# A change to a kernel

A Trainium2 kernel in Tile for eight cores. Each change is traced through the code before it is run; then its result is given, and at the end why.

## The inputs

From the reference program:

~~~python
D_MODEL = 2048
BATCH = 1
SEQ = 256
DEPTH = 2
D_FF = 4 * D_MODEL
NORM_EPS = 1e-6
MLA_HEADS = 8
MLA_Q_RANK = 512
MLA_KV_RANK = 512
MLA_NOPE_DIM = 128
MLA_ROPE_DIM = 64
MLA_V_DIM = 128
ROPE_THETA = 10000.0
Q_BLOCK = 128
MOBA_HEADS = 8
MOBA_HEAD_DIM = 128
MOBA_BLOCK = 256
MOBA_TOPK = 3
MOBA_Q_CHUNK = 16
DIL_WINDOWS = (128, 512, 2048)
DIL_RATES = (1, 4, 16)
N_DIL = 3
DIL_HEADS_PER_GROUP = 4
DIL_HEAD_DIM = 128
SWA_Q_HEADS = 16
SWA_KV_HEADS = 2
SWA_HEAD_DIM = 64
SWA_WINDOW = 128
BAND = 128
EVEN_IN = MLA_Q_RANK + MLA_KV_RANK + MLA_ROPE_DIM + 3 * MOBA_HEADS * MOBA_HEAD_DIM
EVEN_OUT = MLA_HEADS * MLA_V_DIM + MOBA_HEADS * MOBA_HEAD_DIM
ODD_IN = 3 * N_DIL * DIL_HEADS_PER_GROUP * DIL_HEAD_DIM + (SWA_Q_HEADS + 2 * SWA_KV_HEADS) * SWA_HEAD_DIM
ODD_OUT = DIL_HEADS_PER_GROUP * DIL_HEAD_DIM + SWA_Q_HEADS * SWA_HEAD_DIM
kernel_name = "hybrid_mla_moba_dilated_swa_trunk"
_drawn_inputs = setup_float32
def setup_float32(seed: int = 0) -> dict:
    key = jax.random.key(0)
    ks = jax.random.split(key, 15)
    n_even = (DEPTH + 1) // 2
    n_odd = DEPTH // 2
    f32 = jnp.float32
    def w(k, shape, fan_in):
        return jax.random.normal(k, shape, f32) * fan_in ** -0.5
    def gain(k, shape):
        return 1.0 + 0.05 * jax.random.normal(k, shape, f32)
    return {
        "x": jax.random.normal(ks[0], (BATCH, SEQ, D_MODEL), f32),
        "attn_norm": gain(ks[1], (DEPTH, D_MODEL)),
        "mlp_norm": gain(ks[2], (DEPTH, D_MODEL)),
        "w_up": w(ks[3], (DEPTH, D_MODEL, D_FF), D_MODEL),
        "w_down": w(ks[4], (DEPTH, D_FF, D_MODEL), D_FF),
        "ev_w_in": w(ks[5], (n_even, D_MODEL, EVEN_IN), D_MODEL),
        "ev_q_norm": gain(ks[6], (n_even, MLA_Q_RANK)),
        "ev_w_uq": w(ks[7], (n_even, MLA_Q_RANK, MLA_HEADS * (MLA_NOPE_DIM + MLA_ROPE_DIM)), MLA_Q_RANK),
        "ev_kv_norm": gain(ks[8], (n_even, MLA_KV_RANK)),
        "ev_w_ukv": w(ks[9], (n_even, MLA_KV_RANK, MLA_HEADS * (MLA_NOPE_DIM + MLA_V_DIM)), MLA_KV_RANK),
        "ev_w_out": w(ks[10], (n_even, EVEN_OUT, D_MODEL), EVEN_OUT),
        "od_w_in": w(ks[11], (n_odd, D_MODEL, ODD_IN), D_MODEL),
        "od_sinks": 0.5 * jax.random.normal(ks[12], (n_odd, SWA_Q_HEADS), f32),
        "od_w_out": w(ks[13], (n_odd, ODD_OUT, D_MODEL), ODD_OUT),
        "final_norm": gain(ks[14], (D_MODEL,)),
    }
def setup_float32(seed=0):
    import zlib
    import numpy as np
    out = dict(_drawn_inputs(seed))
    spreads = {}
    factors = {'ev_q_norm': 8.0, 'ev_kv_norm': 5.621, 'od_sinks': 10.608}
    for name, (base, spread) in spreads.items():
        noise = np.random.default_rng([zlib.crc32(name.encode()), seed]).standard_normal(out[name].shape)
        drawn = base * np.exp(spread * noise) if base else spread * noise
        out[name] = __import__('jax').numpy.asarray(drawn.astype(out[name].dtype))
    for name, factor in factors.items():
        out[name] = (out[name] * factor).astype(out[name].dtype)
    return out
def setup_inputs():
    return {k: jnp.asarray(v).astype(jnp.bfloat16) for k, v in setup_float32(0).items()}
~~~

## The kernel

This version passes the check below. Parts that the changes do not touch are left out, as marked.

~~~python
import ml_dtypes
import numpy as np
import concourse.bass as bass
from concourse import mybir
BF = mybir.dt.bfloat16
F32 = mybir.dt.float32
ACTF = mybir.ActivationFunctionType
ALU = mybir.AluOpType
AX = mybir.AxisListType
NEG = -1.0e30
EPS = 1e-6
EIGHT = ("core_a", "core_b", "hbm")
G8 = [list(range(8))]
def input_shard_spec():
    return {
        "w_up": (None, None, EIGHT),
        "w_down": (None, EIGHT, None),
        "ev_w_uq": (None, None, EIGHT),
        "ev_w_ukv": (None, None, EIGHT),
    }
def _tables():
    tok = np.concatenate([np.arange(0, 256, 2), np.arange(1, 256, 2)])
    dist = (tok[:, None] - tok[None, :]).astype(np.float64)
    causal = dist >= 0
    def tile_q(m):
        return m.reshape(2, 128, m.shape[1]).transpose(1, 0, 2)
# ... lines 27 to 35 left out
    for c in range(8):
# ... lines 37 to 40 left out
        for g, (w, d) in enumerate(((128, 1), (512, 4), (2048, 16))):
            ok = causal & (dist % d == 0) & (dist <= (w // d) * d)
            b = np.where(ok, -sl12[g * 4 + h] * dist, NEG)
            cols.append(b[mine] if g == 0 else b[mine, mine])
        dil[c] = np.concatenate(cols, 1)
        for j in range(2):
            b = np.where(causal & (dist <= 127), -sl16[2 * c + j] * dist, NEG)
            swa[c, :, :, j, :] = tile_q(b)
    inv = 10000.0 ** (-np.arange(32, dtype=np.float64) / 32)
    ang = tok[:, None] * inv[None]
    cos, sin = np.cos(ang), np.sin(ang)
    rope = np.concatenate([cos, cos, -sin, sin], 1)
    rope = tile_q(rope).reshape(128, 256)
    p = np.arange(128)
    ident = np.eye(128)
    m = np.arange(32)
    same = p[:, None] % 16 == m[None, :] % 16
    sel = np.concatenate([same & (m < 16)[None], same & (m >= 16)[None]], 1).astype(np.float64)
    quad = (p[:, None] % 16 == p[None, :] % 16).astype(np.float64)
    const = np.concatenate([quad, sel, rope], 1)
    f = lambda a: np.ascontiguousarray(a.reshape(a.shape[0], -1), dtype=np.float32)
    f3 = lambda a: np.ascontiguousarray(a.reshape(8, 128, -1), dtype=np.float32)
    bf = lambda a: np.ascontiguousarray(a, dtype=np.float32).astype(ml_dtypes.bfloat16)
    return f(const), bf(ident), bf(mla), bf(moba), f3(np.concatenate([dil, own], 2)), f3(swa)
def kernel(tc, ins, outs):
    nc = tc.nc
    PE, SP = mybir.EngineType.PE, mybir.EngineType.SP
# ... lines 68 to 78 left out
    kvh = nc.sync.snap(pid // 4)
    gpid = nc.gpsimd.partition_id()
    dpid = nc.vector.partition_id()
    dpar = nc.vector.snap(dpid % 2)
    apid = nc.scalar.partition_id()
    apar = nc.scalar.snap(apid % 2)
    K = 1024
    XO, UO, DO = 0, 49 * K, 81 * K
    O0, O1 = 113 * K, 121 * K
    RA, RB, GA, GB = 129 * K, 133 * K, 137 * K, 141 * K
    SA, SB, UT = 145 * K, 149 * K, 153 * K
    TB = 157 * K
    END = 163 * K
    with (
        tc.tile_pool(name="big", bufs=1) as big,
        tc.tile_pool(name="one", bufs=1) as one,
        tc.tile_pool(name="tmp", bufs=2) as tmp,
        tc.tile_pool(name="acc", bufs=4, space=bass.MemoryType.PSUM) as accp,
        tc.tile_pool(name="ps", bufs=4, space=bass.MemoryType.PSUM) as psp,
        tc.manual_schedule(engines={PE, SP, mybir.EngineType.Pool}),
    ):
        def at(shape, dt, off, name):
            return big.tile(shape, dt, offset=off, name=name)
        class Acc:
            def __init__(self, pool, name, shape, dt=F32):
                self.t = pool.tile(shape, dt, name=name, tag="b")
                self.fresh = True
            def mm(self, o, lhsT, rhs, last=False, start=None):
                st = self.fresh if start is None else start
                self.fresh = False
                nc.tensor.matmul(o, lhsT=lhsT, rhs=rhs, start=st, stop=last, skip_group_check=True)
        def acc(shape, name="acc"):
            return Acc(accp, name, shape)
        def ps(shape, name="ps", dt=F32):
            return Acc(psp, name, shape, dt)
        ident = one.tile([128, 128], BF, name="ident")
        gains = one.tile([16, 128], BF, name="gains")
        gainsl = one.tile([8, 128], BF, name="gainsl")
        gains2 = one.tile([6, 128], BF, name="gains2")
        constf = one.tile([128, 192], F32, name="constf")
        scr = one.tile([1, 16], BF, name="scr")
        scrf = one.tile([1, 16], F32, name="scrf")
        mask = at([128, 512], BF, TB, "mask")
        mobab = at([128, 512], BF, TB + K, "mobab")
        rope = at([128, 256], F32, TB + 2 * K, "rope")
        xnat = at([128, 2, 2048], BF, DO, "xnat")
        wur = at([128, 4, 448], BF, DO + 8 * K, "wur")
        wlr = at([128, 16, 128], BF, DO + 12 * K, "wlr")
        wqr = at([128, 16, 2, 128], BF, DO + 16 * K, "wqr")
        wvr = at([128, 16, 128], BF, DO + 24 * K, "wvr")
        wkr = at([128, 16, 64], BF, DO + 28 * K, "wkr")
        xl = at([128, 16, 256], BF, XO, "xl")
        xown = at([128, 2, 256], BF, XO + 8 * K, "xown")
        xh = at([128, 16, 256], BF, XO + 22 * K, "xh")
        wuh = at([128, 4, 448], BF, XO + 30 * K, "wuh")
        wul = at([128, 4, 448], BF, XO + 30 * K + 3584, "wul")
# ... lines 135 to 140 left out
        def half(t_):
            return t_[:].rearrange("p (s f) -> p s f", f=256)
        def quarter(t_, t):
            return t_[:, t * 1024:(t + 1) * 1024].rearrange("p (s f) -> p s f", f=128)
        rcv, gat = [half(t_) for t_ in rcvf], [half(t_) for t_ in gatf]
        rz = at([128, 8, 256], BF, XO + 45 * K, "rz")
        ssg = [one.tile([8, 256], F32, name=f"ssg{i}") for i in range(3)]
        xv = x.rearrange("(i t) d -> i t d", t=2)
        nc.scalar.dma_start(out=ident[:], in_=d_ident[:, :])
        nc.scalar.add_instruction(mybir.InstLoadActFuncSet(
            name=nc.get_next_instruction_name(), engine=mybir.EngineType.Activation, ins=[], outs=[], act_func_set_id=6))
# ... lines 152 to 154 left out
        for i, (nm, l) in enumerate((("mlp_norm", 0), ("attn_norm", 1), ("mlp_norm", 1))):
            g = ins[nm][l].rearrange("(k p) -> k p", p=128)
            nc.gpsimd.dma_start(out=gains2[2 * i:2 * i + 2, :], in_=g[bass.ds(gpid * 2, 2), :])
        for c in range(4):
            nc.sync.dma_start(out=xnat[:, :, c * 512:(c + 1) * 512], in_=xv[:, :, c * 512:(c + 1) * 512])
        win = ins["ev_w_in"][0].rearrange("(k p) c -> p k c", p=128)
        halves = (slice(0, 8), slice(8, 16))
        for ks in halves:
            nc.sync.dma_start(out=wlr[:, ks, :], in_=win[:, ks, bass.ds(pid * 128, 128)])
        sinkb = one.tile([128, 2], BF, name="sinkb")
        sinks = one.tile([128, 2], F32, name="sinks")
# ... lines 166 to 169 left out
        def load_qk(i, ks):
            nc.sync.dma_start(out=wqr[:, ks, i, :], in_=win[:, ks, bass.ds(pid * 128 + (1088 + 1024 * i), 128)])
        load_qk(0, halves[0])
        gates = [-1]
        def gate(after, to=scr):
            gates[0] += 1
            nc.sync.dma_start(out=to[0:1, gates[0]:gates[0] + 1], in_=after)
        def load_up(t, l, parts=range(8)):
            v = ins["w_up"][l].rearrange("(k p) c -> p k c", p=128)
            for i in parts:
                ks = slice(i % 4 * 4 + i // 4, i % 4 * 4 + 4, 2)
                nc.sync.dma_start(out=t[:, ks, :], in_=v[:, ks, :])
        def load_dn(t, l, parts=range(8)):
            v = ins["w_down"][l].rearrange("(k p) c -> p k c", p=128)
            for c in parts:
                nc.sync.dma_start(out=t[:, c, :], in_=v[:, c, :])
        wm = one.tile([128, 256], BF, name="wm")
        nc.vector.memset(wm[:], 0.0)
        onef = one.tile([128, 128], F32, name="onef")
        nc.gpsimd.memset(onef[:], 1.0)
        o512 = one.tile([128, 128], BF, name="o512")
        nc.gpsimd.memset(o512[:], 1.0 / 512)
        o2048 = one.tile([128, 1], BF, name="o2048")
        nc.gpsimd.memset(o2048[:], 1.0 / 2048)
        epst = one.tile([128, 1], F32, name="epst")
        nc.gpsimd.memset(epst[:], EPS)
        def rpow(out_, in_, power, scale=1.0):
            nc.scalar.activation(out_, in_, ACTF.Ln, scale=scale, bias=epst[:, 0:1] if out_.shape[0] == 128 else epst[0:out_.shape[0], 0:1])
            nc.scalar.activation(out_, out_, ACTF.Exp, scale=power)
        gT = one.tile([128, 30], F32, name="gT")
        gTb = one.tile([128, 8], BF, name="gTb")
        def warm(n):
            w_ = psp.tile([128, 256], F32, name="warm", tag="b")
            for _ in range(n):
                nc.tensor.matmul(w_[:], lhsT=wm[:, 0:128], rhs=wm[:], start=True, stop=True, skip_group_check=True)
        with tc.collective(replica_groups=G8, shared_outs=[latag[:]] + [t[:] for t in rcvf + gatf + ssg + [rz]], sems=40) as cc:
            sem_no = [0]
            def bcast(dst, src, **kw):
                s = cc.sems[sem_no[0]]
                sem_no[0] += 1
                inc = cc.remote_dma_broadcast_einops(dst, src, remote_sem=s, **kw)
                cc.wait_inc(s, inc, acquire=[dst])
            ssq4 = one.tile([128, 2, 4], F32, name="ssq4")
            ssq = one.tile([128, 2], F32, name="ssq")
            v0 = one.tile([128, 2], F32, name="v0")
            ev0 = one.tile([128, 2], F32, name="ev0")
            r0 = one.tile([128, 2], F32, name="r0")
            sqj = at([128, 512], BF, SA, "sqj")
            warm(16)
            for b in range(4):
                t4 = psp.tile([128, 4, 256], BF, name="xTp", tag="b")
                for k in range(4):
                    for t in range(2):
                        nc.tensor.transpose(t4[:, k, t * 128:(t + 1) * 128],
                                            xnat[:, t, (b * 4 + k) * 128:(b * 4 + k + 1) * 128], ident[:])
                if b == 0:
                    tp = accp.tile([128, 16], BF, name="gTp", tag="b")
                    nc.tensor.transpose(tp[:], gains[:], ident[0:16, 0:16])
                    nc.vector.tensor_copy(gT[:, 0:16], tp[:])
                for kt in range(4 * b, 4 * b + 4):
                    nc.scalar.activation(xh[:, kt, :], t4[:, kt % 4, :], ACTF.Copy, scale=gT[:, kt:kt + 1])
                for kt in range(4 * b, 4 * b + 4):
                    nc.vector.scalar_tensor_tensor(out=xl[:, kt, :], in0=t4[:, kt % 4, :], scalar=gT[:, kt:kt + 1], in1=xh[:, kt, :],
                                                   op0=ALU.mult, op1=ALU.subtract)
                if b == 0:
                    for t in range(2):
                        nc.scalar.activation(sqj[:], xnat[:, t, b * 512:(b + 1) * 512], ACTF.Square, accum_out=ssq4[:, t, b:b + 1])
            tpl = accp.tile([128, 8], BF, name="gTl", tag="b")
            nc.tensor.transpose(tpl[:], gainsl[:], ident[0:8, 0:8])
            nc.vector.tensor_copy(gT[:, 16:24], tpl[:])
            nc.vector.tensor_copy(gTb[:], tpl[:])
            warm(6)
            plat = acc([128, 256], "plat")
            for x_ in (xh, xl):
                for kt in range(16):
                    plat.mm(plat.t[:], wlr[:, kt, :], x_[:, kt, :], last=kt == 15 and x_ is xl)
            lsend = at([128, 512], BF, O1 + 3 * K, "lsend")
            nc.scalar.copy(lsend[:, 0:256], plat.t[:])
            nc.vector.tensor_tensor(out=lsend[:, 256:512], in0=plat.t[:], in1=lsend[:, 0:256], op=ALU.subtract)
            late = one.tile([128, 1], F32, name="late")
            nc.vector.tensor_scalar(out=late[:], in0=lsend[:, 511:512], scalar1=1.0, scalar2=1.0, op0=ALU.min, op1=ALU.max)
            for b in range(1, 4):
                for t in range(2):
                    nc.scalar.activation(sqj[:], xnat[:, t, b * 512:(b + 1) * 512], ACTF.Square, scale=late[:, 0:1], accum_out=ssq4[:, t, b:b + 1])
            bcast(latag[:], lsend[:], repeat="R p f -> S p R f")
            gate(lsend[0:1, 256:257])
            load_qk(0, halves[1])
            nc.sync.dma_start(out=mask[:], in_=d_mla[:, :])
            for ks in halves:
                load_qk(1, ks)
            nc.sync.dma_start(out=mobab[:], in_=d_moba[bass.ds(pid, 1)].rearrange("o p f -> p (o f)"))
            for ks in halves:
                nc.sync.dma_start(out=wvr[:, ks, :], in_=win[:, ks, bass.ds(pid * 128 + 3136, 128)])
            nc.sync.dma_start(out=constf[:], in_=d_const[:, 0:192])
            wev = ins["ev_w_out"][0]
            nc.sync.dma_start(out=wo0[:, 0, :], in_=wev[bass.ds(pid * 128, 128), :])
            nc.sync.dma_start(out=wo0[:, 1, :], in_=wev[bass.ds(pid * 128 + 1024, 128), :])
            load_up(wup, 0, range(4))
            nc.vector.tensor_copy(xown[:], xnat[:, :, bass.ds(dpid * 256, 256)])
            pkp = acc([128, 2, 64], "pkp")
            for t in range(2):
                for kt in range(16):
                    pkp.mm(pkp.t[:, t, :], xh[:, kt, t * 128:(t + 1) * 128], wkr[:, kt, :], last=kt == 15)
            pqq = acc([128, 256], "pqq")
            def moba_qk(p_, i, ks):
                for kt in range(ks.start, ks.stop):
                    p_.mm(p_.t[:], wqr[:, kt, i, :], xh[:, kt, :], last=kt == 15)
            moba_qk(pqq, 0, halves[0])
            nc.vector.tensor_reduce(out=ssq[:], in_=ssq4[:], axis=AX.X, op=ALU.add)
            nc.vector.tensor_scalar(out=v0[:], in0=ssq[:], scalar1=1.0 / 2048, scalar2=EPS, op0=ALU.mult, op1=ALU.add)
            nc.vector.tensor_scalar(out=ev0[:], in0=v0[:], scalar1=EPS, scalar2=None, op0=ALU.mult)
            nc.scalar.activation(r0[:], v0[:], ACTF.Ln)
            nc.scalar.activation(r0[:], r0[:], ACTF.Exp, scale=-0.5)
            dg = at([128, 2, 2, 128], F32, O1, "dg")
            for t in range(2):
                nc.gpsimd.tensor_scalar(out=dg[:, 0, t, :], in0=ident[:], scalar1=r0[:, t:t + 1], scalar2=None, op0=ALU.mult)
                nc.vector.tensor_scalar(out=dg[:, 1, t, :], in0=ident[:], scalar1=ev0[:, t:t + 1], scalar2=None, op0=ALU.mult)
            pr0 = ps([128, 256], "pr0")
            for t in range(2):
                pr0.mm(pr0.t[:, t * 128:(t + 1) * 128], onef[:], dg[:, 0, t, :], last=True)
            r0b = at([128, 256], F32, O1 + 2 * K, "r0b")
            nc.scalar.copy(r0b[:], pr0.t[:])
            prs = ps([128, 260], "prs")
            for t in range(2):
                prs.mm(prs.t[:, t * 128:(t + 1) * 128], onef[:], dg[:, 1, t, :])
            for j in range(2):
                for t in range(2):
                    prs.mm(prs.t[:, 256 + 2 * j + t:257 + 2 * j + t], dg[:, 1, t, :], onef[:, 0:1])
            for j, (c0, c1, c2) in enumerate(((0, 192, 192), (192, 448, 320))):
                for k in range(4):
                    g = gT[:, 16 + 4 * j + k:17 + 4 * j + k]
                    if j == 0:
                        nc.scalar.activation(wuh[:, k, c0:c1], wur[:, k, c0:c1], ACTF.Copy, scale=g)
                    elif k == 0:
                        nc.gpsimd.tensor_tensor(out=wuh[:, :, c0:c1], in0=wur[:, :, c0:c1], op=ALU.mult,
                                                in1=gTb[:, 4:8].unsqueeze(2).broadcast_to([128, 4, c1 - c0]))
                    nc.vector.scalar_tensor_tensor(out=wul[:, k, c0:c2], in0=wur[:, k, c0:c2], scalar=g, in1=wuh[:, k, c0:c2],
                                                   op0=ALU.mult, op1=ALU.subtract)
            def scores(p_, nscale, bias, width, nsink=None):
                S = tmp.tile([128, width + (nsink is not None)], F32, name=f"S{width}", tag="f2k", bufs=5)
                if nsink is not None:
                    nc.gpsimd.tensor_copy(S[:, width:width + 1], nsink)
                nm = tmp.tile([128, 1], F32, name="nm", bufs=6)
                nc.vector.tensor_tensor_reduce(out=S[:, 0:width], in0=p_, in1=bias, scale=nscale,
                                               scalar=3.0e38 if nsink is None else nsink, op0=ALU.add, op1=ALU.min, accum_out=nm[:])
                return S, nm
            def softmax(S_, width, sink=False):
                S, nm = S_
                l = tmp.tile([128, 1], F32, name="l", bufs=6)
                P = tmp.tile([128, width + sink], BF, name=f"P{width}", tag="p1k", bufs=6)
                nc.scalar.activation(P[:], S[:], ACTF.Exp, bias=nm[:, 0:1], scale=-1.0, accum_out=l[:])
                nc.vector.reciprocal(l[:], l[:])
                nc.vector.tensor_scalar(out=P[:, 0:width], in0=P[:, 0:width], scalar1=l[:, 0:1], scalar2=None, op0=ALU.mult)
                return P
            def transpose_p(P):
                pt = psp.tile([128, 2, 128], BF, name="pt", tag="b")
                for kt in range(2):
                    nc.tensor.transpose(pt[:, kt, :], P[:, kt * 128:(kt + 1) * 128], ident[:])
                PT = tmp.tile([128, 2, 128], BF, name="PT", tag="b1k", bufs=4)
                nc.vector.tensor_copy(PT[:], pt[:])
                return PT
            def attend(PT, v, name):
                po = ps([128, 128], "po")
                for kt in range(2):
                    po.mm(po.t[:], v[:, kt, :], PT[:, kt, :], last=kt == 1)
                o = tmp.tile([128, 128], BF, name=name, bufs=1)
                nc.scalar.copy(o[:], po.t[:])
                return o
            def rope_pack(src, pack_hi2, name):
                a = tmp.tile([128, 2, 64], F32, name="ra", bufs=1)
                b = tmp.tile([128, 2, 64], F32, name="rb", bufs=1)
                rp = rope[:].rearrange("p (t f) -> p t f", t=2)
                nc.vector.tensor_tensor(out=a[:], in0=src, in1=rp[:, :, 0:64], op=ALU.mult)
                nc.vector.tensor_tensor(out=b[:, :, 0:32], in0=src[:, :, 32:64], in1=rp[:, :, 64:96], op=ALU.mult)
                nc.vector.tensor_tensor(out=b[:, :, 32:64], in0=src[:, :, 0:32], in1=rp[:, :, 96:128], op=ALU.mult)
                nc.vector.tensor_tensor(out=a[:], in0=a[:], in1=b[:], op=ALU.add)
                pk = tmp.tile([128, 2, 192], BF, name=name, bufs=1)
                nc.vector.tensor_copy(pk[:, :, 0:64], a[:])
                nc.vector.tensor_tensor(out=pk[:, :, 64:128], in0=a[:], in1=pk[:, :, 0:64], op=ALU.subtract)
                if pack_hi2:
                    nc.vector.tensor_copy(pk[:, :, 128:192], pk[:, :, 0:64])
                return pk
            kpe = at([128, 2, 64], F32, O1 + 5 * K + 512, "kpe")
            for t in range(2):
                nc.scalar.activation(kpe[:, t, :], pkp.t[:, t, :], ACTF.Copy, scale=r0[:, t:t + 1])
            kpk = rope_pack(kpe[:], True, "kpk")
            sq = at([128, 8, 256], BF, UT, "sq")
            nc.scalar.activation(sq[:, 4:8, :], latag[:, 4:8, 0:256], ACTF.Square)
            nc.scalar.activation(sq[:, 0:4, :], latag[:, 0:4, 0:256], ACTF.Square)
            def lat3(o_of, wcols, j, acc_):
                n = 0
                for k in range(4):
                    for w, h in ((wuh, 0), (wuh, 1), (wul, 0)):
                        n += 1
                        acc_.mm(o_of, w[:, k, wcols], latag[:, 4 * j + k, h * 256:(h + 1) * 256], last=n == 12)
            def project_and_send(a, kts, lhs, rhs, evac, hook=None):
                snd = at([128, 8, 256], BF, (SA, SB)[a], "snd")
                bs, k0 = [], 0
                if a == 0:
                    k0 = 6
                    bs = [acc([128, 2, 256], "pj") for sp in range(4)]
# ... lines 371 to 373 left out
                for sp in range(4):
                    b_ = bs[sp] if bs else acc([128, 2, 256], "pj")
                    for i in range(2):
                        for kt in range(k0, kts):
# ... lines 378 to 383 left out
            def mix_begin(w, o):
                banks = [[acc([128, 4, 128], "pj") for h in range(2)] for t in range(2)]
                for t in range(2):
                    for s_ in range(8):
                        b_ = banks[t][s_ // 4]
                        b_.mm(b_.t[:, s_ % 4, :], w[:, 0, 2 * s_ * 128:(2 * s_ + 1) * 128], o[0][t])
                return banks
            def mix_send(w, o, banks):
                snds = [at([128, 2048], BF, off, "snd") for off in (SA, SB)]
                for a in range(2):
                    for t in range(2):
                        for h in range(2):
                            b_ = banks[t][h] if a == 0 else acc([128, 4, 128], "pj")
                            for s_ in range(4):
                                j = 2 * (4 * h + s_) + a
                                for kt in range(1 if a == 0 else 0, 2):
                                    b_.mm(b_.t[:, s_, :], w[:, kt, j * 128:(j + 1) * 128], o[kt][t], last=kt == 1)
                            dst = quarter(snds[a], t)[:, 4 * h:4 * h + 4, :]
                            (nc.vector.tensor_copy if h else nc.scalar.copy)(dst, b_.t[:])
                        bcast(quarter(rcvf[a], t), quarter(snds[a], t), rearrange="R p S f -> S p R f")
            sqt = [one.tile([128, 256], BF, name=f"sqt{a}") for a in range(2)]
            gs = [one.tile([128, 256], BF, name=f"gs{a}") for a in range(2)]
            ssrow = one.tile([1, 256], F32, name="ssrow")
            def reduce_half(stage, a, nres):
                g0 = 24 + 2 * stage
                hi, lo = res
                sm = ps([128, 256], "sm")
                for r in (hi, lo)[:nres]:
                    sm.mm(sm.t[:], ident[:], r[:, a, :])
                for s in range(8):
                    sm.mm(sm.t[:], ident[:], rcv[a][:, s, :], last=s == 7)
                nc.scalar.activation(gs[a][:], sm.t[:], ACTF.Copy, scale=gT[:, g0 + a:g0 + a + 1])
                bcast(gat[a], gs[a][:], repeat="R p f -> S p R f")
                nc.scalar.activation(sqt[a][:], sm.t[:], ACTF.Square)
                nc.vector.tensor_copy(hi[:, a, :], sm.t[:])
                nc.vector.tensor_tensor(out=lo[:, a, :], in0=sm.t[:], in1=hi[:, a, :], op=ALU.subtract)
            def mix_reduce(stage, nres):
                g0 = 24 + 2 * stage
                hi, lo = res
                for a in range(2):
                    for t in range(2):
                        ts = slice(t * 128, (t + 1) * 128)
                        sm = ps([128, 128], "smq")
                        for r in (hi, lo)[:nres]:
                            sm.mm(sm.t[:], ident[:], r[:, a, ts])
                        for s_ in range(8):
                            sm.mm(sm.t[:], ident[:], quarter(rcvf[a], t)[:, s_, :], last=s_ == 7)
                        nc.scalar.activation(gs[a][:, ts], sm.t[:], ACTF.Copy, scale=gT[:, g0 + a:g0 + a + 1])
                        bcast(quarter(gatf[a], t), gs[a][:, ts], repeat="R p f -> S p R f")
                        nc.scalar.activation(sqt[a][:, ts], sm.t[:], ACTF.Square)
                        nc.vector.tensor_copy(hi[:, a, ts], sm.t[:])
                        nc.vector.tensor_tensor(out=lo[:, a, ts], in0=sm.t[:], in1=hi[:, a, ts], op=ALU.subtract)
            def send_stats(stage):
                pr = ps([1, 256], "prow")
                for a in range(2):
                    pr.mm(pr.t[:], o2048[:], sqt[a][:], last=a == 1)
                nc.vector.tensor_copy(ssrow[:], pr.t[:])
                bcast(ssg[stage][:], ssrow[:], repeat="R p f -> S (R p) f")
            def mlp_up(wu):
                uT = at([128, 8, 256], BF, UT, "uT")
                ac = [acc([128, 2, 256], f"up{i}") for i in range(4)]
                def mms(i_, j, s_, a, t, last=False):
                    ct = 2 * i_ + j
                    ac[i_].mm(ac[i_].t[:, j, t * 128:(t + 1) * 128], wu[:, 2 * s_ + a, ct * 128:(ct + 1) * 128],
                              quarter(gatf[a], t)[:, s_, :], last=last)
# ... lines 449 to 453 left out
                for i in range(4):
# ... lines 455 to 457 left out
                                mms(i, j, s_, 1, t, last=s_ == 7)
                    rt = tmp.tile([128, 2, 256], F32, name="rt", tag="f2k", bufs=5)
                    nc.scalar.activation(rt[:], ac[i].t[:], ACTF.Relu)
                    nc.vector.tensor_tensor(out=uT[:, 2 * i:2 * i + 2, :], in0=rt[:], in1=rt[:], op=ALU.mult)
                return uT
            pk1 = acc([128, 256], "pk1")
            lat3(pk1.t[:], slice(192, 320), 1, pk1)
            pqr = acc([128, 2, 64], "pqr")
            for t in range(2):
                for k in range(4):
                    for w, h in ((wuh, 0), (wuh, 1), (wul, 0)):
                        pqr.mm(pqr.t[:, t, :], latag[:, k, h * 256 + t * 128:h * 256 + (t + 1) * 128], w[:, k, 128:192], last=(k == 3 and w is wul))
            qrf = at([128, 2, 64], F32, O1 + 7 * K, "qrf")
            nc.scalar.copy(qrf[:], pqr.t[:])
            qpk = rope_pack(qrf[:], False, "qpk")
            for k in range(4):
                prs.mm(prs.t[:, 0:256], o512[:], sq[:, 4 + k, :], last=k == 3)
            for j in range(2):
                for t in range(2):
                    for k in range(4):
                        prs.mm(prs.t[:, 256 + 2 * j + t:257 + 2 * j + t], sq[:, 4 * j + k, t * 128:(t + 1) * 128], o512[:, 0:1], last=k == 3)
            rl = tmp.tile([128, 260], F32, name="rl", bufs=1)
            nc.scalar.activation(rl[:], prs.t[:], ACTF.Ln)
            nc.scalar.activation(rl[:], rl[:], ACTF.Exp, scale=-0.5)
            rqs = tmp.tile([128, 2], F32, name="rqs", bufs=1)
            nc.vector.tensor_scalar(out=rqs[:], in0=rl[:, 256:258], scalar1=-(192.0 ** -0.5), scalar2=None, op0=ALU.mult)
            pq1 = acc([128, 256], "pq1")
            lat3(pq1.t[:], slice(0, 128), 0, pq1)
            kf = at([128, 256], F32, SB, "kf")
            kh = at([128, 2, 256], BF, SB + 2 * K, "kh")
            qh = at([128, 2, 256], BF, SB + 3 * K, "qh")
            lv = tmp.tile([128, 2, 128], BF, name="lv", bufs=1)
            nc.vector.tensor_tensor(out=kf[:], in0=pk1.t[:], in1=rl[:, 0:256], op=ALU.mult)
            nc.scalar.copy(kh[:, 0, :], kf[:])
            nc.vector.tensor_tensor(out=kh[:, 1, :], in0=kf[:], in1=kh[:, 0, :], op=ALU.subtract)
            nc.scalar.copy(qh[:, 0, :], pq1.t[:])
            nc.vector.tensor_tensor(out=qh[:, 1, :], in0=pq1.t[:], in1=qh[:, 0, :], op=ALU.subtract)
            khh = at([128, 256], BF, O1 + 6 * K, "khh")
            klo = at([64, 256], BF, O1 + 6 * K + 512, "klo")
            pk_ = psp.tile([128, 2, 256], BF, name="pk", tag="b")
            for t in range(2):
                nc.tensor.transpose(pk_[0:64, 0, t * 128:(t + 1) * 128], kpk[:, t, 0:64], ident[:])
                nc.tensor.transpose(pk_[64:128, 0, t * 128:(t + 1) * 128], kpk[:, t, 128:192], ident[:])
                nc.tensor.transpose(pk_[0:64, 1, t * 128:(t + 1) * 128], kpk[:, t, 64:128], ident[:])
            nc.scalar.copy(khh[:], pk_[:, 0, :])
            nc.scalar.copy(klo[:], pk_[0:64, 1, :])
            pq_ = psp.tile([128, 256], BF, name="pq", tag="b")
            for t in range(2):
                nc.tensor.transpose(pq_[:, t * 128:(t + 1) * 128], qpk[:, t, 0:128], ident[:])
            qhl = at([128, 256], BF, O1 + 7 * K + 512, "qhl")
            nc.scalar.copy(qhl[:], pq_[:])
            moba_qk(pqq, 0, halves[1])
            SA_ = []
            for qt in range(2):
                q_ = slice(qt * 128, (qt + 1) * 128)
                pS = ps([128, 256], "pS2")
                pS.mm(pS.t[:], qhl[:, q_], khh[:])
                pS.mm(pS.t[:], qhl[0:64, q_], klo[:])
                pS.mm(pS.t[:], qh[:, 0, q_], kh[:, 0, :])
                pS.mm(pS.t[:], qh[:, 1, q_], kh[:, 0, :])
                pS.mm(pS.t[:], qh[:, 0, q_], kh[:, 1, :], last=True)
                SA_.append(scores(pS.t[:], rqs[:, qt:qt + 1], mask[:, qt * 256:(qt + 1) * 256], 256))
            plv = acc([128, 2, 128], "plv")
# ... lines 521 to 524 left out
            for t in range(2):
                nc.scalar.activation(lv[:, t, :], plv.t[:, t, :], ACTF.Copy, scale=rl[:, 258 + t:259 + t])
            PA = [softmax(SA_[qt], 256) for qt in range(2)]
            pkk = acc([128, 256], "pkk")
            for ks in halves:
                moba_qk(pkk, 1, ks)
            mq = at([128, 256], BF, O1 + 4 * K, "mq")
            mk = at([128, 256], BF, O1 + 4 * K + 512, "mk")
            nc.vector.scalar_tensor_tensor(out=mq[:], in0=pqq.t[:], scalar=128.0 ** -0.5, in1=r0b[:], op0=ALU.mult, op1=ALU.mult)
            nc.vector.tensor_tensor(out=mk[:], in0=pkk.t[:], in1=r0b[:], op=ALU.mult)
            PTA0 = transpose_p(PA[0])
            SB_ = []
            for qt in range(2):
                pS = ps([128, 256], "pS")
                pS.mm(pS.t[:], mq[:, qt * 128:(qt + 1) * 128], mk[:], last=True)
                SB_.append(scores(pS.t[:], -1.0, mobab[:, qt * 256:(qt + 1) * 256], 256))
            PB = [softmax(SB_[qt], 256) for qt in range(2)]
# ... lines 542 to 544 left out
            for t in range(2):
                for kt in range(16):
                    pv.mm(pv.t[:, t, :], xh[:, kt, t * 128:(t + 1) * 128], wvr[:, kt, :], last=kt == 15)
            mv = at([128, 2, 128], BF, O1 + 5 * K, "mv")
            for t in range(2):
                nc.scalar.activation(mv[:, t, :], pv.t[:, t, :], ACTF.Copy, scale=r0[:, t:t + 1])
            banks = mix_begin(wo0, [[o_[:] for o_ in oA]])
            PTB = [transpose_p(P_) for P_ in PB]
            oB = [attend(PTB[t], mv, f"oB{t}") for t in range(2)]
            res = [one.tile([128, 2, 256], BF, name="resh"), one.tile([128, 2, 256], BF, name="resl")]
            pxo = psp.tile([128, 2, 256], BF, name="pxo", tag="b")
            for t in range(2):
                for a in range(2):
                    nc.tensor.transpose(pxo[:, a, t * 128:(t + 1) * 128], xown[:, t, a * 128:(a + 1) * 128], ident[:])
            nc.vector.tensor_copy(res[0][:], pxo[:])
            tp2 = psp.tile([128, 6], BF, name="gTp2", tag="b")
            nc.tensor.transpose(tp2[:], gains2[:], ident[0:6, 0:6])
            nc.vector.tensor_copy(gT[:, 24:30], tp2[:])
            mix_send(wo0, [[o_[:] for o_ in oA], [o_[:] for o_ in oB]], banks)
            mix_reduce(0, 1)
# ... lines 565 to 567 left out
            selb = one.tile([128, 2, 32], BF, name="selb")
            nc.gpsimd.tensor_copy(selb[:].rearrange("p a b -> p (a b)"), constf[:, 128:192])
            gFb = one.tile([128, 256], BF, name="gFb")
            for j in range(8):
# ... lines 572 to 577 left out
            wv2 = at([128, 16, 128], BF, XO + 24 * K, "wv2")
            wo1 = at([128, 2, 2048], BF, O1, "wo1")
            dilb = at([128, 512], F32, TB, "dilb")
            swab = at([128, 2, 2, 256], F32, TB + 2 * K, "swab")
            ownm = one.tile([128, 2], F32, name="ownm")
# ... lines 583 to 588 left out
            def row_stats(stage, power):
                pm = ps([128, 256], "pm")
                pm.mm(pm.t[:], onef[0:8, :], ssg[stage][:], last=True)
                rb = tmp.tile([128, 256], F32, name="rbc", bufs=1)
                rpow(rb[:], pm.t[:], power)
                return rb
            send_stats(0)
            uT = mlp_up(wup)
            nc.gpsimd.tensor_scalar(out=sinks[:], in0=sinkb[:], scalar1=-1.0, scalar2=None, op0=ALU.mult)
            r2b = row_stats(0, -1.0)
            def evac_r2(dst, src, i):
                nc.vector.tensor_tensor(out=dst, in0=src, in1=r2b[:].unsqueeze(1).broadcast_to([128, 2, 256]), op=ALU.mult)
            lhs1 = lambda kt, j: wdn[:, kt, j * 128:(j + 1) * 128]
            rhs1 = lambda kt: uT[:, kt, :]
            def mid():
                reduce_half(1, 0, 2)
                gate(gs[0][0:1, 0:1])
                nc.sync.dma_start(out=wsk[:, :, 0:64], in_=wod[:, :, bass.ds(kvh * 64 + 5632, 64)])
                nc.sync.dma_start(out=wsk[:, :, 64:128], in_=wod[:, :, bass.ds(kvh * 64 + 5760, 64)])
# ... lines 608 to 618 left out
            def combined(a, srange, last):
                for s in srange:
                    kt = 2 * s + a
                    for i in range(4):
                        b1[i // 2].mm(b1[i // 2].t[:, i % 2, :], wcb[:, kt, i * 128:(i + 1) * 128], gat[a][:, s, :], last=last and s == 7)
            def local(a, last):
                for s in range(8):
                    kt = 2 * s + a
                    la = last and s == 7
                    b4.mm(b4.t[:, 1, :], wsk[:, kt, :], gat[a][:, s, :], last=la)
                    b4.mm(b4.t[:, 0, :], wsq[:, kt, :], gat[a][:, s, :], last=la)
# ... lines 630 to 648 left out
            nc.vector.tensor_copy(sso[:], ssg[1][:, bass.ds(dpar * 128, 128)])
            pm = ps([128, 512], "pm1")
            pm.mm(pm.t[:, 0:256], onef[0:8, :], ssg[1][:], last=True)
            pm.mm(pm.t[:, 256:384], onef[0:8, :], sso[:], last=True)
            for t in range(2):
                pm.mm(pm.t[:, 384 + t:385 + t], ssg[1][:, t * 128:(t + 1) * 128], onef[0:8, 0:1], last=True)
            pm.mm(pm.t[:, 386:387], sso[:], onef[0:8, 0:1], last=True)
            r1 = at([128, 387], F32, XO + 36 * K, "r1")
# ... lines 657 to 686 left out
            psv = psp.tile([128, 2, 64], BF, name="psv", tag="b")
# ... lines 688 to 707 left out
            SW = [[scores(pW[j].t[:, qt, :], -1.0, swab[:, qt, j, :], 256, sinks[:, j:j + 1]) for qt in range(2)] for j in range(2)]
            SD = scores(pD.t[:], -1.0, dilb[:], 512)
            warm(16)
            PD = softmax(SD, 512)
            PW = [[softmax(SW[j][qt], 256, True) for qt in range(2)] for j in range(2)]
            pdv = psp.tile([128, 3, 128], BF, name="pdv", tag="b")
# ... lines 714 to 719 left out
            ptd = psp.tile([128, 4, 128], BF, name="ptd", tag="b")
            for i in range(4):
                nc.tensor.transpose(ptd[:, i, :], PD[:, i * 128:(i + 1) * 128], ident[:])
            PTD = tmp.tile([128, 4, 128], BF, name="PTD", tag="b1k", bufs=4)
# ... lines 724 to 727 left out
            oD = tmp.tile([128, 256], BF, name="oD", bufs=1)
# ... lines 729 to 732 left out
            def window_out(qt):
                ptw = psp.tile([128, 2, 2, 128], BF, name="ptw", tag="b")
                for j in range(2):
                    for kt in range(2):
                        nc.tensor.transpose(ptw[:, j, kt, :], PW[j][qt][:, kt * 128:(kt + 1) * 128], ident[:])
                PTW = tmp.tile([128, 2, 2, 128], BF, name="PTW", tag="b1k", bufs=4)
                nc.vector.tensor_copy(PTW[:], ptw[:])
                return PTW
            def window_av(PTW, qt):
                pow_ = ps([128, 128], "pow")
                for j in range(2):
                    hs = slice(64 * j, 64 * j + 64)
                    for kt in range(2):
                        pow_.mm(pow_.t[hs, :], sv_[:, kt, :], PTW[:, j, kt, :], last=kt == 1, start=kt == 0)
                oW = tmp.tile([128, 128], BF, name=f"oW{qt}", bufs=1)
                nc.scalar.copy(oW[:], pow_.t[:])
                oWt.append(oW[:])
# ... lines 750 to 763 left out
        with tc.collective(replica_groups=G8, shared_outs=[yr[0][:], yr[1][:], yall[0][:], yall[1][:]], sems=12) as c2:
            n2 = [0]
            def bcast2(dst, src, **kw):
                s = c2.sems[n2[0]]
                n2[0] += 1
                inc = c2.remote_dma_broadcast_einops(dst, src, remote_sem=s, **kw)
                c2.wait_inc(s, inc, acquire=[dst])
            pxn = psp.tile([128, 2, 256], BF, name="pxn", tag="b")
# ... lines 772 to 780 left out
            r2n = tmp.tile([128, 2], F32, name="r2n", bufs=1)
            rpow(r2n[:], pm.t[:], -1.0)
            def down(t, hook=None):
                cols = [(512 * j, 512) for j in range(4)] if t == 0 else [(0, 512), (512, 512), (1024, 512), (1536, 256), (1792, 256)]
                for j, (c0, n) in enumerate(cols):
# ... lines 786 to 796 left out
            def finish(t):
# ... lines 798 to 801 left out
                fs = tmp.tile([128, 1], F32, name="fs")
                fj = tmp.tile([128, 256], BF, name="fj", tag="b1k", bufs=4)
# ... lines 804 to 806 left out
                fr = tmp.tile([128, 1], F32, name="fr")
                rpow(fr[:], pf.t[:], -0.5, 1.0 / 2048)
                y = tmp.tile([128, 256], BF, name="y", tag="b1k", bufs=4)
# ... lines 810 to 820 left out
~~~

## The check

Each version is built for the chip and then run in the instruction-level simulator with its race detector on. The run must end, and the outputs must be finite and agree with the reference within bounds. A version can fail by a data race, a semaphore race, a deadlock, NaN or inf, wrong values, a read of memory that it has not written, or a refusal by the build. The simulator fills memory that was never written with NaN and refuses most reads of bytes that still belong to an earlier tile. Tile gives a tile its slot at its first write; tiles of one tag take their slots in the order in which the code first writes them, while other ready work may be reordered; a deadlock over slots is found when the kernel is built. The race detector takes semaphore waits and drains, with what follows from them, as order. Queue order serves between TensorE's matmuls and transposes, except in the row-tile case below; on another engine it does not order a compute instruction's write after an earlier compute instruction's read, whatever the distance. It also counts as data races, when nothing orders them, two engines on one PSUM bank and 32-partition quadrant, reads included; two matmuls from different row tiles of one tiling mode into one bank and quadrant; and two Pool instructions in which different Q7 cores both read or both write the same 16 partitions, the cores being counted from each operand's start partition. A wait on an engine's compute instruction covers its earlier compute instructions. Most reads of SBUF or PSUM bytes last written under another tensor's name are refused, padding included.

## Change 1, to the kernel above

~~~diff
--- before.py
+++ after.py
@@ -216,28 +216,33 @@
             r0 = one.tile([128, 2], F32, name="r0")
             sqj = at([128, 512], BF, SA, "sqj")
             warm(16)
-            for b in range(4):
-                t4 = psp.tile([128, 4, 256], BF, name="xTp", tag="b")
-                for k in range(4):
+            for b in range(8):
+                t2 = (accp if b % 2 else psp).tile([128, 2, 256], BF, name="xTp", tag="b")
+                for k in range(2):
                     for t in range(2):
-                        nc.tensor.transpose(t4[:, k, t * 128:(t + 1) * 128],
-                                            xnat[:, t, (b * 4 + k) * 128:(b * 4 + k + 1) * 128], ident[:])
+                        nc.tensor.transpose(t2[:, k, t * 128:(t + 1) * 128],
+                                            xnat[:, t, (b * 2 + k) * 128:(b * 2 + k + 1) * 128], ident[:])
                 if b == 0:
-                    tp = accp.tile([128, 16], BF, name="gTp", tag="b")
+                    tp = psp.tile([128, 16], BF, name="gTp", tag="b")
                     nc.tensor.transpose(tp[:], gains[:], ident[0:16, 0:16])
                     nc.vector.tensor_copy(gT[:, 0:16], tp[:])
-                for kt in range(4 * b, 4 * b + 4):
-                    nc.scalar.activation(xh[:, kt, :], t4[:, kt % 4, :], ACTF.Copy, scale=gT[:, kt:kt + 1])
-                for kt in range(4 * b, 4 * b + 4):
-                    nc.vector.scalar_tensor_tensor(out=xl[:, kt, :], in0=t4[:, kt % 4, :], scalar=gT[:, kt:kt + 1], in1=xh[:, kt, :],
-                                                   op0=ALU.mult, op1=ALU.subtract)
-                if b == 0:
                     for t in range(2):
-                        nc.scalar.activation(sqj[:], xnat[:, t, b * 512:(b + 1) * 512], ACTF.Square, accum_out=ssq4[:, t, b:b + 1])
+                        nc.scalar.activation(sqj[:], xnat[:, t, 0:512], ACTF.Square, accum_out=ssq4[:, t, 0:1])
+                for k in range(2):
+                    kt = 2 * b + k
+                    nc.scalar.activation(xh[:, kt, :], t2[:, k, :], ACTF.Copy, scale=gT[:, kt:kt + 1])
+                for k in range(2):
+                    kt = 2 * b + k
+                    (nc.vector).scalar_tensor_tensor(out=xl[:, kt, :], in0=t2[:, k, :], scalar=gT[:, kt:kt + 1], in1=xh[:, kt, :],
+                                                op0=ALU.mult, op1=ALU.subtract)
             tpl = accp.tile([128, 8], BF, name="gTl", tag="b")
             nc.tensor.transpose(tpl[:], gainsl[:], ident[0:8, 0:8])
             nc.vector.tensor_copy(gT[:, 16:24], tpl[:])
             nc.vector.tensor_copy(gTb[:], tpl[:])
+            late1 = one.tile([128, 1], F32, name="late1")
+            nc.gpsimd.tensor_scalar(out=late1[:], in0=xh[:, 15, 255:256], scalar1=1.0, scalar2=1.0, op0=ALU.min, op1=ALU.max)
+            for t in range(2):
+                nc.scalar.activation(sqj[:], xnat[:, t, 512:1024], ACTF.Square, scale=late1[:, 0:1], accum_out=ssq4[:, t, 1:2])
             warm(6)
             plat = acc([128, 256], "plat")
             for x_ in (xh, xl):
@@ -248,7 +253,7 @@
             nc.vector.tensor_tensor(out=lsend[:, 256:512], in0=plat.t[:], in1=lsend[:, 0:256], op=ALU.subtract)
             late = one.tile([128, 1], F32, name="late")
             nc.vector.tensor_scalar(out=late[:], in0=lsend[:, 511:512], scalar1=1.0, scalar2=1.0, op0=ALU.min, op1=ALU.max)
-            for b in range(1, 4):
+            for b in range(2, 4):
                 for t in range(2):
                     nc.scalar.activation(sqj[:], xnat[:, t, b * 512:(b + 1) * 512], ACTF.Square, scale=late[:, 0:1], accum_out=ssq4[:, t, b:b + 1])
             bcast(latag[:], lsend[:], repeat="R p f -> S p R f")
@@ -275,26 +280,6 @@
                 for kt in range(ks.start, ks.stop):
                     p_.mm(p_.t[:], wqr[:, kt, i, :], xh[:, kt, :], last=kt == 15)
             moba_qk(pqq, 0, halves[0])
-            nc.vector.tensor_reduce(out=ssq[:], in_=ssq4[:], axis=AX.X, op=ALU.add)
-            nc.vector.tensor_scalar(out=v0[:], in0=ssq[:], scalar1=1.0 / 2048, scalar2=EPS, op0=ALU.mult, op1=ALU.add)
-            nc.vector.tensor_scalar(out=ev0[:], in0=v0[:], scalar1=EPS, scalar2=None, op0=ALU.mult)
-            nc.scalar.activation(r0[:], v0[:], ACTF.Ln)
-            nc.scalar.activation(r0[:], r0[:], ACTF.Exp, scale=-0.5)
-            dg = at([128, 2, 2, 128], F32, O1, "dg")
-            for t in range(2):
-                nc.gpsimd.tensor_scalar(out=dg[:, 0, t, :], in0=ident[:], scalar1=r0[:, t:t + 1], scalar2=None, op0=ALU.mult)
-                nc.vector.tensor_scalar(out=dg[:, 1, t, :], in0=ident[:], scalar1=ev0[:, t:t + 1], scalar2=None, op0=ALU.mult)
-            pr0 = ps([128, 256], "pr0")
-            for t in range(2):
-                pr0.mm(pr0.t[:, t * 128:(t + 1) * 128], onef[:], dg[:, 0, t, :], last=True)
-            r0b = at([128, 256], F32, O1 + 2 * K, "r0b")
-            nc.scalar.copy(r0b[:], pr0.t[:])
-            prs = ps([128, 260], "prs")
-            for t in range(2):
-                prs.mm(prs.t[:, t * 128:(t + 1) * 128], onef[:], dg[:, 1, t, :])
-            for j in range(2):
-                for t in range(2):
-                    prs.mm(prs.t[:, 256 + 2 * j + t:257 + 2 * j + t], dg[:, 1, t, :], onef[:, 0:1])
             for j, (c0, c1, c2) in enumerate(((0, 192, 192), (192, 448, 320))):
                 for k in range(4):
                     g = gT[:, 16 + 4 * j + k:17 + 4 * j + k]
@@ -349,10 +334,6 @@
                 if pack_hi2:
                     nc.vector.tensor_copy(pk[:, :, 128:192], pk[:, :, 0:64])
                 return pk
-            kpe = at([128, 2, 64], F32, O1 + 5 * K + 512, "kpe")
-            for t in range(2):
-                nc.scalar.activation(kpe[:, t, :], pkp.t[:, t, :], ACTF.Copy, scale=r0[:, t:t + 1])
-            kpk = rope_pack(kpe[:], True, "kpk")
             sq = at([128, 8, 256], BF, UT, "sq")
             nc.scalar.activation(sq[:, 4:8, :], latag[:, 4:8, 0:256], ACTF.Square)
             nc.scalar.activation(sq[:, 0:4, :], latag[:, 0:4, 0:256], ACTF.Square)
@@ -470,6 +451,30 @@
             qrf = at([128, 2, 64], F32, O1 + 7 * K, "qrf")
             nc.scalar.copy(qrf[:], pqr.t[:])
             qpk = rope_pack(qrf[:], False, "qpk")
+            nc.vector.tensor_reduce(out=ssq[:], in_=ssq4[:], axis=AX.X, op=ALU.add)
+            nc.vector.tensor_scalar(out=v0[:], in0=ssq[:], scalar1=1.0 / 2048, scalar2=EPS, op0=ALU.mult, op1=ALU.add)
+            nc.vector.tensor_scalar(out=ev0[:], in0=v0[:], scalar1=EPS, scalar2=None, op0=ALU.mult)
+            nc.scalar.activation(r0[:], v0[:], ACTF.Ln)
+            nc.scalar.activation(r0[:], r0[:], ACTF.Exp, scale=-0.5)
+            dg = at([128, 2, 2, 128], F32, O1, "dg")
+            for t in range(2):
+                nc.gpsimd.tensor_scalar(out=dg[:, 0, t, :], in0=ident[:], scalar1=r0[:, t:t + 1], scalar2=None, op0=ALU.mult)
+                nc.vector.tensor_scalar(out=dg[:, 1, t, :], in0=ident[:], scalar1=ev0[:, t:t + 1], scalar2=None, op0=ALU.mult)
+            pr0 = ps([128, 256], "pr0")
+            for t in range(2):
+                pr0.mm(pr0.t[:, t * 128:(t + 1) * 128], onef[:], dg[:, 0, t, :], last=True)
+            r0b = at([128, 256], F32, O1 + 2 * K, "r0b")
+            nc.scalar.copy(r0b[:], pr0.t[:])
+            prs = ps([128, 260], "prs")
+            for t in range(2):
+                prs.mm(prs.t[:, t * 128:(t + 1) * 128], onef[:], dg[:, 1, t, :])
+            for j in range(2):
+                for t in range(2):
+                    prs.mm(prs.t[:, 256 + 2 * j + t:257 + 2 * j + t], dg[:, 1, t, :], onef[:, 0:1])
+            kpe = at([128, 2, 64], F32, O1 + 5 * K + 512, "kpe")
+            for t in range(2):
+                nc.scalar.activation(kpe[:, t, :], pkp.t[:, t, :], ACTF.Copy, scale=r0[:, t:t + 1])
+            kpk = rope_pack(kpe[:], True, "kpk")
             for k in range(4):
                 prs.mm(prs.t[:, 0:256], o512[:], sq[:, 4 + k, :], last=k == 3)
             for j in range(2):
~~~

### Trace

1. The hunks in order.
 - Input transposes: four `t4` tiles (psp, 2 KiB) become eight `t2` tiles (`[128, 2, 256]` BF, 1 KiB), even `b` from psp and odd `b` from accp, tag "b". `gTp` moves from accp to psp, and the `b == 0` squares move ahead of the `xh` copies.
 - New `late1` is computed on Pool from `xh[:, 15, 255:256]`; two squares with `scale=late1` fill `ssq4[:, t, 1:2]`.
 - The `late` loop becomes `range(2, 4)`.
 - The `ssq`/`v0`/`ev0`/`r0`/`dg`/`pr0`/`r0b`/`prs` block moves to after `qpk`.
 - `kpe` and `kpk` move to the end of that block. No semaphore or broadcast line changes.

2. Index cover of the transposes. Trip b=0 covers k=0,1, source columns 0:128 and 128:256, and kt=0,1. Trip b=3 covers columns 768:1024 and kt=6,7. Trip b=7 covers columns 1792:2048 and kt=14,15. Each trip fills `t2[:, 0:2, 0:256]` with four transposes before any copy reads it, and the copies use `t2[:, k, :]` with `kt = 2 * b + k`. All sixteen kt of `xh` and `xl` are written once. The transpose output is BF as `xnat` and `ident` are, and its unit-step runs of 128 start on 4-byte boundaries, the form in which the Trainium skill's PSUM page has each element land at its own address.

3. The scale operand. At b=0 `gT[:, 0:16]` is written from `tp`, whose transpose comes after those of `t2`; the `xh` copies come after it in code. Later trips use columns up to 15. Every column has its writer before its first read.

4. psp slots, four banks, first writes in code order: warm(16), xTp0, gTp, xTp2, then xTp4, xTp6, warm(6). xTp4 needs one release: the warm tile has no reader beyond its own matmuls, and gTp is freed by the `gT` copy. xTp6 needs another: xTp0 is freed by its `xl` operations, which need only gT and `xh`. None of these readers waits on a later TensorE instruction, so no cycle forms here.

5. accp slots: xTp1, xTp3, xTp5 and xTp7 fill four banks. tpl needs xTp1 free, plat xTp3, pkp xTp5, pqq xTp7, all by ScalarE and VectorE readers of earlier trips. Then pk1 takes tpl's slot (freed by the `gT` and `gTb` copies), pqr takes plat's (freed by the `lsend` pair), and pq1 needs pkp's, pqq still being live until `mq`.

6. Does pq1 now deadlock, since pkp's reader `kpe` has moved later? `kpe` needs `r0`, which needs `ssq4`, which needs the squares. The last squares need `late`, from `lsend`, from plat. None of them depends on pq1 or on any matmul after plat. In TensorE order the moved pr0 and prs matmuls and the prs square sums come before pq1. They need `dg`, `onef`, `sq` and `o512`, and `sq` needs only `latag`. The chain closes at `nc.scalar.activation(kpe[:, t, :], pkp.t[:, t, :], ...)`, which can always run.

7. psp after the move: pr0, prs, pk_, pq_, pS2. pr0 and prs take slots of finished xTp and warm tiles. pr0 is freed by `nc.scalar.copy(r0b[:], pr0.t[:])`, and prs by the `rl` Ln, whose last matmul is ahead of pk_ on TensorE. pk_ and pq_ therefore find space, and each pS2 follows copies that need no pS2.

8. Does the reversed order of `qpk` and `kpk` cause a cycle? If both shared a tag with bufs=1, `kpk` would wait for the transposes of `qpk`, which come after those of `kpk` on TensorE, a deadlock. `attend` settles it: its tile uses variable `o` with `name=name, bufs=1`, and `oB0` and `oB1` must be live together through `mix_send`, where a=0,t=1 comes before a=1,t=0. Sharing by variable would already lock the passing kernel, so the tag follows the name, and `kpk` and `qpk` have separate slots. `ra` and `rb` are shared, but qpk's use ends at its `pk[:, :, 64:128]` subtract, which needs no TensorE work after the `pqr` matmuls. `rope` is read-only.

9. Fixed-offset buffers. `dg` takes O1 to O1+2K, `r0b` to O1+3K, `lsend` O1+3K to O1+4K, `kpe` O1+5.5K to O1+6K, `qrf` O1+7K to O1+7.5K. They are disjoint, so writing `qrf` before `kpe` destroys nothing. `khh`, `klo`, `qhl`, `mq`, `mk` and `mv` come later and at other offsets. `wo1` reuses O1 much later. No printed tile between the old and new places lies on `dg` or `r0b`.

10. Readers of the moved values. `r0b` is first read by `mq`; `r0` by `dg`, `kpe` and `mv`; `kpk` by the pk_ transposes; prs by the square sums directly after the block. All stand after the new place. No retained line between the old and new places names `r0`, `dg`, `r0b`, `prs`, `kpe` or `kpk`.

11. prs accumulation. Its first matmul has start set, which on the skill's PSUM page clears the bank's bits; the others have it clear and overwrite fresh columns, then the `sq` matmuls add. Order and flags inside the bank are unchanged, and pr0 has its own bank.

12. `ssq4` columns: 0 from b=0, 1 from `late1`, 2 and 3 from the `late` loop; `tensor_reduce` reads all four after them. `late1` is max(min(x,1),1) = 1 for finite x, so the scale is exact. Its Pool operands are both SBUF over all 128 partitions, and xh kt 15 is written by ScalarE before it. `sqj` at SA is overwritten only by ScalarE, with tracked dependencies.

13. Pool order is manual: `late1`, later the `wuh` product, then the `dg` pair. `late1` needs xh 15, `wuh` needs `gTb` and `wur`, `dg` needs `r0`. None waits on Pool work behind it. Could ScalarE reading one half of `t2` meet VectorE reading the other? Both touch one tile's bank, where Tile serialises two engines. SBUF growth is one `[128, 1]` F32 tile.

14. No fault found. The riskiest changed access is pq1's slot, which depends on the delayed read of pkp; `kpe` needs only `r0` and pkp, so it closes. Forecast: the version passes, the remaining doubt lying in lines left out and scheduling near the moved block.

Verdict before the run: it passes the check (chance of passing: 88 in 100).

### Result

The version passed the check.

## Why change 1 passed

A near version was refused by the build:

~~~text
ValueError: I-250: Engine Pool is invalid for TensorScalarPtr instruction. Must be DVE. A scalar_tensor_tensor runs only on the Vector engine (DVE), and the compiler refuses the program. Use nc.vector.scalar_tensor_tensor
~~~

From that version to this one:

~~~diff
--- before.py
+++ after.py
@@ -234,5 +234,5 @@
                 for k in range(2):
                     kt = 2 * b + k
-                    (nc.gpsimd if b in (3, 5) else nc.vector).scalar_tensor_tensor(out=xl[:, kt, :], in0=t2[:, k, :], scalar=gT[:, kt:kt + 1], in1=xh[:, kt, :],
+                    (nc.vector).scalar_tensor_tensor(out=xl[:, kt, :], in0=t2[:, k, :], scalar=gT[:, kt:kt + 1], in1=xh[:, kt, :],
                                                 op0=ALU.mult, op1=ALU.subtract)
             tpl = accp.tile([128, 8], BF, name="gTl", tag="b")
~~~

The weakest point is the engine of the `xl` step. In the passing version `(nc.vector).scalar_tensor_tensor(out=xl[:, kt, :], in0=t2[:, k, :], ...)` runs on VectorE for all eight `b`. The near version chose `nc.gpsimd if b in (3, 5)`, so `kt` 6, 7, 10 and 11 went to Pool: four instructions. That is the only line that differs. The build answered "Engine Pool is invalid for TensorScalarPtr instruction. Must be DVE", so the deciding rule comes from the message: this instruction exists only on DVE. The message does not name the `kt`.

Those four instructions would also read `t2`, a PSUM tile of `accp` for odd `b`. The Trainium skill's PSUM page says GpSimd cannot touch PSUM and that the verifier fails such an operand. The message does not report that part, and no run shows it.

The rest holds by order. Eight `t2` tiles alternate between two pools of four banks, and their readers need only `gT` and `xh`. The `r0` block stands before the first uses of `mq`, `pk_` and the `prs` sums. `pkp`'s bank is released by `kpe`, whose inputs need no matmul after `pkp`'s own, so `pq1` gets a slot. `late1` on Pool takes only SBUF operands.

On a chip. No chip run of this version is shown, and a pass in the simulator leaves that open.

The trace in hindsight. The forecast was right. Step 6 is too wide if "None of them" includes `kpe`: the chain to `r0` needs no matmul after `plat`, while `kpe` also reads `pkp`, whose matmuls follow `plat`. Step 5 does not establish that `pq1` needs `pkp`'s bank in particular, since `pqr`'s bank is freed by the `qrf` copy without any later matmul. Recounted: sixteen `kt` over eight trips, four `accp` banks then `tpl`, `plat`, `pkp`, `pqq`, and `dg` of 2048 bytes ending where `r0b` begins. Steps 5 and 6 decided the slot question by following `pkp` to `kpe`. Step 8 inferred from `oB0` and `oB1` that tags follow `name`; the build's acceptance agrees with it. Missing is a legality test of the `xl` instruction's engine: step 13 only mentions VectorE reading the tile, and step 12 tests Pool operands for `late1` alone. Step 10's "No retained line" also spans lines left out between the two places, which could not be checked.

To carry over. When an elementwise step on a PSUM tile is spread over engines, check for each engine that it has that instruction and that it can reach PSUM; `scalar_tensor_tensor` on Pool is refused by the build.
